# A change to a kernel

A Trainium2 kernel in raw Bass. Each change is traced through the code before it is run; then its result is given, and at the end why.

## The inputs

From the reference program:

~~~python
D_MODEL = 1024
BATCH = 1
SEQ = 512
DEPTH = 4
N_MIXERS = 3
EPS = 1e-6
CHUNK = 128
A_WIDTH = 2 * D_MODEL
A_GROUPS = 8
A_GROUP_DIM = A_WIDTH // A_GROUPS
HEAD_DIM = 128
B_HEADS = D_MODEL // HEAD_DIM
B_PATTERNS = ((128, 1), (512, 4), (2048, 16))
N_B_GROUPS = len(B_PATTERNS)
B_WIDTH = B_HEADS * HEAD_DIM
B_IN_WIDTH = 3 * N_B_GROUPS * B_WIDTH + B_WIDTH
ROPE_DIM = HEAD_DIM // 4
ROPE_THETA = 500000.0
POOL_SIZES = (2, 4, 8, 16)
N_POOL = len(POOL_SIZES)
C_WIDTH = 2 * D_MODEL
C_GROUP = C_WIDTH // N_POOL
N_A = (DEPTH + 2) // 3
N_B = (DEPTH + 1) // 3
N_C = DEPTH // 3
DEPTH_2 = 2
GRID_W = 64
CTX_LEN = 256
N_LAYERS_A = (DEPTH_2 + 2) // N_MIXERS
N_LAYERS_B = (DEPTH_2 + 1) // N_MIXERS
N_LAYERS_C = DEPTH_2 // N_MIXERS
N_MOD = 6
HEAD_DIM_2 = 64
N_HEADS = D_MODEL // (2 * HEAD_DIM_2)
V_HEAD_DIM = 2 * HEAD_DIM_2
Q_BLOCK = 128
ROPE_THETA_2 = 10000.0
D_FF = 4 * D_MODEL
HYENA_EMB_DIM = 33
HYENA_FILTER_ORDER = 64
HYENA_SHORT_WIDTH = 3
CONV_WIDTH = 31
def setup_inputs(seed=0):
    out = dict(first_inputs(seed))
    for name, value in second_inputs(seed + 1).items():
        if name != "x":
            out[name + "_2"] = value
    return out
def setup_inputs(seed=0):
    import zlib
    import numpy as np
    out = dict(_drawn_inputs(seed))
    spreads = {}
    factors = {'b_q_gain': 7.577,
     'b_k_gain': 6.677,
     'norm_mix_pre_2': 3.272,
     'norm_mix_post_2': 4.014,
     'norm_mlp_pre_2': 3.641,
     'norm_mlp_post_2': 4.183,
     'attn_lambda_2': 8.0,
     'attn_subln_2': 7.015,
     'hy_b_in_2': 5.621,
     'hy_b_short_2': 6.767,
     'hy_filt_freq_2': 5.085,
     'hy_b_out_2': 8.0}
    for name, (base, spread) in spreads.items():
        noise = np.random.default_rng([zlib.crc32(name.encode()), seed]).standard_normal(out[name].shape)
        drawn = base * np.exp(spread * noise) if base else spread * noise
        out[name] = jnp.asarray(drawn.astype(out[name].dtype))
    for name, factor in factors.items():
        out[name] = (out[name] * factor).astype(out[name].dtype)
    return out
~~~

## The kernel

This version passes the check below. Parts that the changes do not touch are left out, as marked.

~~~python
from contextlib import ExitStack
import numpy as np
import concourse.bass as bass
from concourse import mybir
F32 = mybir.dt.float32
F32R = mybir.dt.float32r
BF16 = mybir.dt.bfloat16
ALU = mybir.AluOpType
ACT = mybir.ActivationFunctionType
AX = mybir.AxisListType
P = 128
S = 512
D = 1024
KD = D // P
TT = S // P
# ... lines 16 to 18 left out
AW = 2 * D
# ... lines 20 to 30 left out
PACKS = [
    [("norm_gain", 4 * KD), ("a_v_gain", 2 * AW // P), ("c_scale", AW // P), ("b_q_gain", 3), ("b_k_gain", 3),
# ... lines 33 to 50 left out
class Signal:
    def __init__(self, sem, step, counted):
        self.sem, self.step, self.counted = sem, step, counted
        self.n, self.at = 0, {}
    def did(self, *event):
        self.n += self.step
        self.at[event] = self.n
        return self.sem, self.step
    def also(self, *event):
        self.at[event] = self.n
    def of(self, *event):
        return self.sem, (self.counted[event] if self.counted is not None else 1)
# ... lines 63 to 65 left out
    def then_inc(self, *a):
        return self
    def wait_ge(self, *a):
        return self
    def sem_inc(self, *a):
        return self
    def matmul(self, *a, **k):
        return self
# ... lines 74 to 90 left out
POST_ORDER = [1, 0, 3, 2, 5, 4, 7, 6]
BESIDE = [(fi, w) for fi in range(2) for w in range(2)]
def panels_of(I):
    src, at = [], {}
    def add(w, k0, n0, *name):
        at[name] = len(src)
        src.append(w.rearrange("(k p) n -> p k n", p=P)[:, k0:k0 + KD, n0:n0 + 256])
# ... lines 98 to 104 stand in the diff
                add(win, 0, q * 256, L, "u", q)
            for n in range(4):
                add(wout, half * KD, n * 256, L, "o", half, n)
    def mlp(L, l):
        for iq in range(4):
            for n in range(4):
                add(I["w_mlp_in_2"][l], 0, iq * D + n * 256, L, "i", iq, n)
# ... lines 112 to 123 left out
    for g in range(4):
        for n in range(2):
            add(I["c_w_in"][0], 0, g * 512 + n * 256, "C", "x", g, n)
        for n in range(2):
            add(I["c_w_in"][0], 0, AW + g * 512 + n * 256, "C", "z", g, n)
        at["C", "w", g] = len(src)
        src.append(I["c_w_grp"][0][g].rearrange("(k p) n -> p k n", p=P))
# ... lines 131 to 135 left out
        for part, name in enumerate("qkv"):
# ... lines 137 to 140 left out
    for m, part in H_PARTS:
# ... lines 142 to 145 left out
    return src, at
def setting(nc, ctx, I):
    E = Env()
# ... lines 149 to 153 left out
    E.x = sb("x", [P, KD, S])
    E.Yh, E.Yl = phase(("Yh", [P, KD, S], F32R), ("Yl", [P, KD, S], F32R))
    _, E.hdX = phase(("overYl7", [P, 2 * KD - 1, S], F32), ("hdX", [64, S], F32))
    E.fY, = phase(("fY", [P, 2 * KD, S], F32))
    E.wtH, _, E.pwH = phase(("wtH", [P, TT, 512], F32), ("overY1", [P, TT, S], F32), ("pwH", [P, 4, S], F32))
    sb("overY", [P, 2 * KD, S])
    E.Wr, = phase(("Wr", [P, SLOTS, 2048], F32))
    E.Wl = sb("Wl", [P, SLOTS, 2048], F32R)
    E.Wh = sb("Wh", [P, SLOTS, 2048], F32R)
    E.ones, E.ident = sb("ones", [P, P]), sb("ident", [P, P])
    E.PK = sb("PK", [P, NCOL])
    E.mod = sb("mod", [P, 112])
    E.GC = sb("GC", [P, 2, 5, KD])
    E.sc2 = sb("sc2", [P, KD, 2])
    E.eps = sb("eps", [P, 2])
    E.acc = sb("acc", [P, S])
    E.rc = sb("rc", [P, 2, TT])
    E.rs = sb("rs", [P, 2, S])
    E.sq = sb("sq", [P, 2, S])
    E.tmp = sb("tmp", [P, 4, S])
    E.ps = [ctx.enter_context(nc.psum_tensor(f"ps{b}", [P, S], F32)) for b in range(4)]
    E.psx = ctx.enter_context(nc.psum_tensor("psx", [P, 4, S], F32))
    E.psf = E.psx[:].rearrange("p b n -> p (b n)")
    E.tmpf = E.tmp[:].rearrange("p b n -> p (b n)")
    E.kspec = nc.dram_tensor("kspec", (2, TT, P, D), F32).ap()
    sb("line", [P, 16])
    with ExitStack() as over:
        E.Ah, E.Al = sb("Ah", [P, KD, S], F32R, over), sb("Al", [P, KD, S], F32R, over)
        E.stage, E.rows = phase(("stage", [P, TT, D], F32), ("rows", [P, 4, P], F32))
        E.vA, E.wsT, E.bA, E.szA, E.modw, E.macc, E.ssA, E.vst = phase(
            ("vA", [P, TT, AW], F32), ("wsT", [P, 8, P], F32), ("bA", [P, 8, P], F32), ("szA", [P, 2, S], F32),
            ("modw", [P, 2, 2, 512], F32), ("macc", [P, 512], F32), ("ssA", [P, 16], F32), ("vst", [P, 2, S], F32))
        E.QB, E.KB, E.VB, E.maskB, E.PB, E.ropeB, E.stB, E.PTB, E.szB = phase(
            ("QB", [P, 3, 2, S], F32), ("KB", [P, 3, 2, S], F32), ("VB", [P, 3, TT, 256], F32),
            ("maskB", [P, 4, 512], BF16), ("PB", [P, 2, 512], F32), ("ropeB", [32, 2, S], F32),
            ("stB", [P, B_UNITS, 4], F32), ("PTB", [P, 4, 512], F32), ("szB", [P, S], F32))
        E.xcC, E.s0C, E.s1C, E.Ch, E.Cl, E.szC, E.cntC = phase(
            ("xcC", [P, 2, S + 16], F32), ("s0C", [P, S + 16], F32), ("s1C", [P, S + 16], F32),
            ("Ch", [P, 4, S], F32R), ("Cl", [P, 4, S], F32R), ("szC", [P, 4, S], F32), ("cntC", [P, 4, S], F32))
        (E.QD1, E.KD1, E.VD1, E.QD0, E.KD0, E.VD0, E.Uh, E.Ul, E.PD, E.ropeD, E.stD, E.colF) = phase(
            ("QD1", [P, 2, S], F32), ("KD1", [P, 2, NK], F32), ("VD1", [P, TT + CT, 256], F32),
            ("QD0", [P, 2, S], F32), ("KD0", [P, 2, NK], F32), ("VD0", [P, TT + CT, 256], F32),
            ("Uh", [P, KD, CTX], F32R), ("Ul", [P, KD, CTX], F32R), ("PD", [P, 2, NK], F32),
            ("ropeD", [P, 2, S], F32), ("stD", [P, 24], F32), ("colF", [P, 16], F32))
        E.cst, E.xctx, E.csq, E.zF, E.kF, E.aF, E.hdF, E.w1F, E.w2F = phase(
            ("cst", [P, CT, D], F32), ("xctx", [P, KD, CTX], F32), ("csq", [P, 4, CTX], F32), ("zF", [33, S], F32),
            ("kF", [64, S], F32), ("aF", [64, S], F32), ("hdF", [64, 2, S], F32), ("w1F", [33, 64], F32), ("w2F", [64, 2, 64], F32))
        _, E.hsF, E.tabF = phase(("overD1", [P, 8, S], F32), ("hsF", [P, 2, 2, TT, 512], F32), ("tabF", [P, 2, TT, 256], F32))
        E.yt, = phase(("yt", [P, KD, S], F32))
        E.x0H, E.wH, _, E.uH = phase(("x0H", [P, KD, S], F32), ("wH", [P, KD, S], F32), ("over1", [P, 2, TT, 512], F32),
                                     ("uH", [P, 2, S + 2], F32))
    E.dlF, E.woF, E.decF, E.kcF = phase(("dlF", [P, D], F32), ("woF", [64, 2 * D], F32), ("decF", [P, 2, S], F32), ("kcF", [P, 2, 2, 512], F32))
    E.leave, = phase(("leave", [P, TT, D], F32))
    E.kS11, _, E.tabI, _, E.tabH, E.kS10, _, E.soH = phase(
        ("kS11", [P, 2, 2, 512], F32), ("overAh", [P, TT, S], F32), ("tabI", [P, 2, 2, 512], F32), ("over0", [P, TT + 2 * KD, S], F32),
        ("tabH", [P, 2, TT, 256], F32), ("kS10", [P, 2, 2, 512], F32), ("overu", [P, TT, 512], F32), ("soH", [P, 512], F32))
    _, E.sumH = phase(("over00", [P, 4 * KD + TT, S], F32), ("sumH", [P, 4, S], F32))
    E.kS0 = E.fY[:].rearrange("p (w h f) n -> p w h f n", w=2, h=2)[:, :, 1, :, :]
    E.p1D = E.rs[:].rearrange("p a n -> p (a n)")[:, 0:NK]
    E.rowA, E.sumA = E.rs[:, 1, 0:63], E.rs[:, 1, P:2 * P]
    E.wsr = E.vst[:].rearrange("p a n -> p (a n)").rearrange("p (g n) -> p g n", g=8)
    E.PT, E.gateB = (E.tmp, E.PTB), (E.sq[:, 0, :], E.szB[:])
    E.QD, E.KD, E.VD = (E.QD0, E.QD1), (E.KD0, E.KD1), (E.VD0, E.VD1)
    E.lamD = E.PD[:, 0, 0:256].rearrange("p (a n) -> p a n", a=4)
# ... lines 218 to 225 stand in the diff
def spectrum(E, n):
    t = (2, 10, 5, 13)[n]
    return E.fY[:, t:t + 3, :]
def back_bank(half, n):
    return n if half else (5, 7, 4, 6)[n]
def filtered(E, half, fi):
    return (E.kS10, E.kS11)[fi] if half else E.kS0[:, :, fi::2, :]
def pk(E, name, i):
    return E.PK[:, COL[name] + i:COL[name] + i + 1]
def shift(E, l, c, k, ctx=False):
# ... lines 236 to 238 left out
    E.signals = {n: Signal(s, step, counted and counted[n]) for n, (s, step) in sems.items()}
    E.T, E.X, E.HI, E.LO, E.A, E.V, E.G = (E.signals[n] for n in ("tile", "aux", "hi", "lo", "act", "dve", "pool"))
    E.RAW = [E.signals[f"raw{s}"] for s in range(SLOTS)]
    E.MODW = [E.signals["modw0"], E.signals["modw1"]]
    E.STK = [E.signals[f"stk{n}"] for n in range(4)]
# ... lines 244 to 247 left out
def sp_program(E, sp):
    LDX, T = E.signals["ld_x"], E.T
    for b in range(TT):
        sp.dma_start(E.stage[:, b, :], E.I["x"][0, b * P:(b + 1) * P, :]).then_inc(*LDX.did(b))
    for p, src in enumerate(E.panels):
# ... lines 253 to 255 left out
        sp.dma_start(E.Wr[:, s, :].rearrange("p (k n) -> p k n", k=src.shape[1]), src).then_inc(*E.RAW[s].did(p))
# ... lines 257 to 261 left out
def pool_program(E, pool):
    A, V, G, HI, LO, X = E.A, E.V, E.G, E.HI, E.LO, E.X
    x, tmp = E.x, E.tmp
    def split(p):
        s = p % SLOTS
        pool.wait_ge(*HI.of(p))
        for c in range(0, 2048, 512):
            part = slice(c, c + 512)
            last = pool.tensor_tensor(E.Wl[:, s, part], E.Wr[:, s, part], E.Wh[:, s, part].bitcast(F32), ALU.subtract)
        last.then_inc(*LO.did(p))
    def ahead(*name):
        p = E.at[name] + 2
        if p < len(E.panels):
            split(p)
    def norm(L, hi, lo, cols=S):
        for k in range(1, KD, 2):
            pool.wait_ge(*A.of("nh", L, k))
            pool.tensor_tensor(lo[:, k, :], tmp[:, k % 4, 0:cols], hi[:, k, :].bitcast(F32), ALU.subtract).then_inc(*G.did("h", L, k))
    def out(L, half):
        for n in range(4):
            ahead(L, "o", half, n)
    def mixer_a(L):
        norm(L, E.Ah, E.Al)
# ... lines 285 to 287 left out
        for n in range(8):
            ahead(L, "v", n)
        for half in range(2):
            for q in range(4 * half, 4 * half + 4):
                ahead(L, "z", q)
                ahead(L, "u", q)
            out(L, half)
    def mixer_b():
        norm("B", E.Ah, E.Al)
        for i in range(4):
            t = 0
            for g in range(3):
                for qk in range(2):
                    for f in range(2):
                        if t:
                            rope(i, t - 1)
                        if f == 0:
                            ahead("B", "qk", i, g, qk)
                        t += 1
            for g in range(3):
                ahead("B", "v", i, g)
                if g == 0:
                    rope(i, 11)
            ahead("B", "z", i)
# ... lines 312 to 321 left out
    def mixer_c():
        norm("C", E.Ah, E.Al)
        for g in range(4):
            for n in range(2):
                ahead("C", "x", g, n)
            for n in range(2):
                ahead("C", "z", g, n)
            ahead("C", "w", g)
            if g % 2:
                out("C", g // 2)
    def post(L, half=None):
# ... lines 333 to 336 left out
        if half is not None:
# ... lines 338 to 347 left out
    def attention():
        norm("D", E.Ah, E.Al)
        norm("U", E.Uh, E.Ul, CTX)
        for i in range(4):
            for name in "qkv":
                ahead("D", name, i)
# ... lines 354 to 361 left out
    def mlp(L, half=None):
        norm(L, E.Ah, E.Al)
        for iq in range(4):
            for n in range(4):
                ahead(L, "i", iq, n)
# ... lines 367 to 371 left out
    def hyena():
        norm("H", E.Ah, E.Al)
        def mirror(half, fi):
# ... lines 375 to 381 left out
            elif fi == 0:
# ... lines 383 to 396 left out
        for m, part in H_PARTS:
            ahead("H", "i", m, part)
# ... lines 399 to 425 left out
def pe_program(E, pe):
    T, X, A, V, G, LO = E.T, E.X, E.A, E.V, E.G, E.LO
    x, tmp, tmpf, sq, rc, rs, ones, ident, psx, psf = E.x, E.tmp, E.tmpf, E.sq, E.rc, E.rs, E.ones, E.ident, E.psx, E.psf
    Ah, Al, Yh, Yl = E.Ah, E.Al, E.Yh, E.Yl
    bank = [E.ps[b][:] for b in range(4)] + [psx[:, b, :] for b in range(4)]
    emptied = {}
    def into(b):
        if b in emptied:
            pe.wait_ge(*emptied[b])
    def begin(*name):
        pe.wait_ge(*LO.of(E.at[name]))
        return E.at[name]
    def used(p):
        T.also("used", p)
    def mm3(o, ah, al, bh, bl, first, last):
        pe.matmul(o, ah, bh, start=first, stop=False)
        pe.matmul(o, ah, bl, start=False, stop=False)
        return pe.matmul(o, al, bh, start=False, stop=last)
    def part(W, p, k, c0, c1, kt):
        return W[:, p % SLOTS, :].rearrange("p (k n) -> p k n", k=kt)[:, k, c0:c1]
    def tile_f(p, n, hi, lo, b, event, emptied_by, ready=None, kt=KD, cols=S):
        into(b)
        for k in range(kt):
            if ready:
                pe.wait_ge(*ready(k))
            m = mm3(bank[b][:, 0:cols], part(E.Wh, p, k, n * P, n * P + P, kt), part(E.Wl, p, k, n * P, n * P + P, kt),
                    hi[:, k, :], lo[:, k, :], k == 0, k == kt - 1)
        m.then_inc(*T.did(*event))
        emptied[b] = emptied_by
    def tile_t(p, pair, hi, lo, b, event, emptied_by):
        into(b)
        for j, t in enumerate(pair):
            for k in range(KD):
                m = mm3(bank[b][:, j * 256:(j + 1) * 256], hi[:, k, t * P:(t + 1) * P], lo[:, k, t * P:(t + 1) * P],
                        part(E.Wh, p, k, 0, 256, KD), part(E.Wl, p, k, 0, 256, KD), k == 0, k == KD - 1)
        m.then_inc(*T.did(*event))
        emptied[b] = emptied_by
    def first_f(L, p, banks, events, emptied_by):
        for b in banks:
            into(b)
        for k in range(KD):
            pe.wait_ge(*A.of("nh", L, k))
            for f, b in enumerate(banks):
                pe.matmul(bank[b], part(E.Wh, p, k, f * P, f * P + P, KD), Ah[:, k, :], start=(k == 0), stop=False)
                pe.matmul(bank[b], part(E.Wl, p, k, f * P, f * P + P, KD), Ah[:, k, :], start=False, stop=False)
            pe.wait_ge(*h_ready(L)(k))
            for f, b in enumerate(banks):
                m = pe.matmul(bank[b], part(E.Wh, p, k, f * P, f * P + P, KD), Al[:, k, :], start=False, stop=(k == KD - 1))
# ... lines 474 to 494 stand in the diff
        return lambda k: V.of(L, "y", half, k)
    def awake(n):
        into(5)
        for _ in range(n):
            pe.matmul(bank[5][:, 0:P], ident[:], ones[:], start=True, stop=True)
    def rms_sum(src, o, event, cols=S, classes=False):
        for t in range(cols // P):
            tokens = by_token(src)[:, t] if classes else src[:, t * P:(t + 1) * P]
# ... lines 503 to 508 left out
    def norm_sums(L, before):
        into(6)
# ... lines 511 to 513 left out
        emptied[6] = A.of("rsq", L)
        into(7)
# ... lines 516 to 518 left out
        emptied[7] = V.of("nt", L, 7)
        awake(7)
    def square_sum(k, event):
        for q in range(TT):
            m = pe.matmul(psx[32 * q:32 * q + 32, 2, 0:P], ones[:, 0:32], sq[:, k % 2, q * P:(q + 1) * P], start=(k == 0), stop=(k == KD - 1))
        m.then_inc(*X.did(*event))
    def root_spread(L):
        into(7)
# ... lines 527 to 530 left out
        emptied[7] = V.of("nt", L, 7)
    def out(L, half, done=0, beside_tile=None):
# ... lines 533 to 542 left out
    def preamble():
# ... lines 544 to 546 left out
        for k in range(KD):
            b = k % 4
            into(b)
            for t in range(TT):
                m = pe.transpose(bank[b][:, t * P:(t + 1) * P], E.stage[:, t, k * P:(k + 1) * P], ident[:])
            m.then_inc(*X.did("x_t", k))
            emptied[b] = V.of("x", k)
# ... lines 554 to 558 left out
        emptied[6] = A.of("rsq", "A0")
        pe.wait_ge(*E.signals["ld_rows"].of(sum(len(p) for p in PACKS) - 1))
        off = 0
        for n, p in enumerate(PACKS):
            r = sum(c for _, c in p)
# ... lines 564 to 566 left out
        emptied[4] = V.of("PK")
# ... lines 568 to 570 left out
    def mixer_a(L, j, before):
        if before:
            norm_sums(L, before)
        def mod_sum(nb):
            whos = (0, 1) if j == 0 and nb < 4 else (0,)
            if nb == 0:
                into(5)
            for who in whos:
                pe.wait_ge(*V.of("mac", L, nb, who))
                t = E.szA[:, 0, :] if who else E.macc[:]
                row = nb + 12 * who
                for r in range(4):
                    m = pe.matmul(psx[32 * r:32 * r + 32, 1, 0:P], E.rowA[:, 31 - row:63 - row], t[:, r * P:(r + 1) * P], start=(row == 0), stop=(row == 11))
                m.then_inc(*X.did("modsum", L, nb, who))
        def mod_turn(f):
            if f:
                pe.wait_ge(*V.of("modrow", L))
                pe.transpose(psx[:, 1, P:2 * P], E.sumA, ident[:]).then_inc(*X.did("modturn", L))
                emptied[5] = V.of("mod", L)
            else:
# ... lines 591 to 603 stand in the diff
            b = 2 + g // 4
            into(4 + b)
            m = pe.transpose(psx[:, b, (g % 4) * P:(g % 4) * P + P], E.wsr[:, g, :], ident[:])
            if g % 4 == 3:
                m.then_inc(*X.did(L, "wsT", g // 4))
                emptied[4 + b] = V.of(L, "wsT", g // 4)
        for half in range(2):
            for q in range(4 * half, 4 * half + 4):
                p = begin(L, "z", q)
                for f in range(2):
                    tile_f(p, f, Ah, Al, 2 + f, (L, "z", q, f), A.of(L, "z", q, f))
                    if q + f == 0:
                        mod_sum(3)
                used(p)
                for f in range(2):
                    into(4 + 2 * f)
# ... lines 620 to 623 left out
                    emptied[4 + 2 * f] = V.of(L, "mixr", q, f)
                p = begin(L, "u", q)
                for f in range(2):
                    tile_f(p, f, Ah, Al, f, (L, "u", q, f), V.of(L, "yu", q, f))
                used(p)
                if q < 7:
                    mod_sum(q + 4)
# ... lines 631 to 633 left out
    def mixer_b():
        QB, KB, VB, PB = E.QB, E.KB, E.VB, E.PB
        norm_sums("B", "A0")
        def ssq(i, t):
            r = t % 2
            into(4 + r)
            pe.wait_ge(*A.of("B", "sq", i, t))
            pe.matmul(psx[:, r, :], ones[:], sq[:, r, :], start=True, stop=True).then_inc(*X.did("B", "ssq", i, t))
            emptied[4 + r] = A.of("B", "sqrt", i, t)
        def qk(i, t):
            g, w, f = t // 4, t // 2 % 2, t % 2
            if f:
                p = E.at["B", "qk", i, g, w]
# ... lines 647 to 650 left out
            elif i or t >= 2:
                tile_f(p, f, Ah, Al, t % 3, ("B", "qk", i, t), A.of("B", "cp", i, t))
# ... lines 653 to 656 left out
        def value(i, n):
            g, u = n // 2, n % 2
            p = E.at["B", "v", i, g] if u else begin("B", "v", i, g)
            event = ("B", "v", i, g, u)
            tile_t(p, (2 * u, 2 * u + 1), Ah, Al, u, event, (V if g else A).of(*event))
            if u:
                used(p)
        def gate(i, f):
            p = E.at["B", "z", i] if f else begin("B", "z", i)
            tile_f(p, f, Ah, Al, f, ("B", "z", i, f), A.of("B", "zc", i, f))
            if f:
                used(p)
        def scores(i, u):
            hh, r = u // 4, u % 4
            b, c0 = 4 + u % 2, u % 4 * P
            into(b)
            if r == 0:
                pe.wait_ge(*G.of("B", "rope", i, 10 + hh))
            for q in range(4):
                t = max(q - 1, 0)
                pe.matmul(bank[b][32 * q:32 * q + 32, 0:256], QB[:, 0, hh, c0 + 32 * q:c0 + 32 * q + 32], near_keys(KB[:, 0, hh, :], t), start=True, stop=True)
            for g in (1, 2):
                m = pe.matmul(bank[b][:, (g + 1) * P:(g + 2) * P], QB[:, g, hh, c0:c0 + P], KB[:, g, hh, c0:c0 + P], start=True, stop=True)
            m.then_inc(*X.did("B", "s", i, u))
            emptied[b] = V.of("B", "sc", i, u)
        def flip(i, u):
            b = 6 + u % 2
            into(b)
            pe.wait_ge(*V.of("B", "pn", i, u))
            for n in range(4):
                m = pe.transpose(bank[b][:, n * P:(n + 1) * P], PB[:, u % 2, n * P:(n + 1) * P], ident[:])
            m.then_inc(*X.did("B", "flip", i, u))
            emptied[b] = A.of("B", "fe", i, u)
        def far(i, u):
            hh, r = u // 4, u % 4
            if r == 0:
                into(2 + hh)
# ... lines 694 to 697 left out
            for g in (1, 2):
                pe.matmul(bank[2 + hh][:, r * P:(r + 1) * P], VB[:, g, r, hh * P:(hh + 1) * P], E.PT[hh][:, r, (g + 1) * P:(g + 2) * P],
                          start=(r == 0 and g == 1), stop=False)
        def close(i, hh):
            for q in range(4):
                for c in range(2 if q else 1):
                    t = max(q - 1, 0) + c
                    m = pe.matmul(near(bank[2 + hh], q), VB[:, 0, t, hh * P:(hh + 1) * P], E.PT[hh][:, :, c * P + 32 * q:c * P + 32 * q + 32],
                                  start=False, stop=(q == 3 and c == 1))
            m.then_inc(*X.did("B", "pv", i, hh))
            emptied[2 + hh] = V.of("B", "yz", i, hh)
# ... lines 709 to 715 left out
        def part_out(c, k0, k1):
            p = E.at["B", "o", 0, c // 2]
            if c % 2 == 0 and k0 == 0:
                begin("B", "o", 0, c // 2)
            for k in range(k0, k1):
                if k == 0:
                    into(c)
                pe.wait_ge(*V.of("B", "y", 0, k))
                m = mm3(bank[c], part(E.Wh, p, k, c % 2 * P, c % 2 * P + P, KD), part(E.Wl, p, k, c % 2 * P, c % 2 * P + P, KD), Yh[:, k, :], Yl[:, k, :],
                        k == 0, k == KD - 1)
            if k1 == KD:
                m.then_inc(*T.did("B", "o", 0, c))
                emptied[c] = V.of("B", "o", 0, c)
        for i in range(4):
# ... lines 730 to 733 left out
            value(i, 0)
            ssq(i, 11)
            value(i, 1)
            for n in range(B_UNITS):
                if n < 4:
                    value(i, n + 2)
                elif n % 2 == 0:
# ... lines 741 to 747 left out
                elif n == 5:
# ... lines 749 to 751 left out
                elif n == 6:
# ... lines 753 to 759 left out
        for c in range(3):
            part_out(c, 7, 8)
            if c == 1:
                used(E.at["B", "o", 0, 0])
        tile_f(E.at["B", "o", 0, 1], 1, Yh, Yl, 3, ("B", "o", 0, 3), V.of("B", "o", 0, 3))
        used(E.at["B", "o", 0, 1])
        out("B", 0, 2)
    def mixer_c():
        norm_sums("C", "B")
        for g in range(4):
            for part_, by in (("x", "xc"), ("z", "z")):
                for n in range(2):
# ... lines 772 to 776 left out
                    for f in range(2):
                        c = 2 * n + f
                        tile_f(p, f, Ah, Al, c, ("C", part_, g, c), A.of("C", by, g, c))
# ... lines 780 to 829 left out
        emptied[b] = A.of("F", "odd" if e else "even", half, fi, w)
    def post(L, last, half=None):
# ... lines 832 to 841 left out
        emptied[7] = V.of("pt", L, 6)
# ... lines 843 to 854 left out
        emptied[6] = A.of("rsq", {"D": "M0", "M0": "H", "H": "M1"}[L])
# ... lines 856 to 863 left out
    def attention():
        norm_sums("D", "A3")
        hd = E.hdX[:].rearrange("p (i e) -> p e i", e=2)
        def tile(i, s):
# ... lines 868 to 879 left out
            elif s == 3:
                p = begin("D", "k", i)
                into(b)
                for f in range(2):
                    for k in range(KD):
                        if i + f == 0:
                            pe.wait_ge(*h_ready("U")(k))
# ... lines 887 to 964 left out
        def filt(half, t, r):
# ... lines 966 to 971 left out
            pe.matmul(bank[3], lhs, E.woF[:, r * D + c0:r * D + c0 + 512], start=True, stop=True).then_inc(*X.did("F", "w", half, t, r))
# ... lines 973 to 1009 left out
    def mlp(L, last, half=None):
# ... lines 1011 to 1026 left out
    def hyena():
# ... lines 1028 to 1039 left out
        def forward(half, fi, b0):
# ... lines 1041 to 1044 left out
            for w in range(2):
                for e in range(2):
                    b = b0 + 2 * w + e
                    into(b)
                    for k in (2 * e, 2 * e + 1):
                        m = pe.matmul(bank[b], E.tabH[:, w, k, fi * P:(fi + 1) * P], wt[:, k, :], start=(k == 2 * e), stop=(k == 2 * e + 1))
                    emptied[b] = V.of("H", "pre" if e else "ys", half, fi)
            m.then_inc(*X.did("H", "f", half, fi))
        def back(half, n, b):
            into(b)
            for e in range(2):
                for w in range(2):
                    for fi in range(2):
                        m = pe.matmul(bank[b][:, e * 256:(e + 1) * 256], filtered(E, half, fi)[:, e, w, n * P:(n + 1) * P],
                                      E.tabI[:, w, fi, e * 256:(e + 1) * 256], start=(w + fi == 0), stop=(w + fi == 2))
            m.then_inc(*X.did("H", "b", half, n))
            emptied[b] = V.of("H", "y", 0, 4 * half + n)
        nb = 0
        for m, part_ in H_PARTS:
# ... lines 1064 to 1066 left out
            else:
                for f in range(2):
                    tile_f(p, f, Ah, Al, (nb + f) % 4, ("H", "i", m, part_, f), A.of("H", "u", m, part_, f))
# ... lines 1070 to 1092 left out
    def output():
        for q in range(2):
            pe.wait_ge(*V.of("px", "M1", 4 * q + 2))
            pe.wait_ge(*G.of("px", "M1", 4 * q + 3))
            for t in range(TT):
                b = (4, 5, 6, 3, 0, 1, 2, 7)[4 * q + t]
                into(b)
                for k in range(4):
                    m = pe.transpose(bank[b][:, k * P:(k + 1) * P], x[:, 4 * q + k, t * P:(t + 1) * P], ident[:])
# ... lines 1102 to 1121 left out
def act_program(E, act):
    T, X, A, V, G, HI, RAW, MODW, STK = E.T, E.X, E.A, E.V, E.G, E.HI, E.RAW, E.MODW, E.STK
    x, tmp, tmpf, sq, rc, rs, psx, psf, ps, eps, acc = E.x, E.tmp, E.tmpf, E.sq, E.rc, E.rs, E.psx, E.psf, E.ps, E.eps, E.acc
    Yh = E.Yh
    I = E.I
    def split(p):
        s = p % SLOTS
        act.wait_ge(*RAW[s].of(p))
        act.activation(E.Wh[:, s, :], E.Wr[:, s, :], ACT.Copy).then_inc(*HI.did(p))
    def ahead(*name):
        p = E.at[name] + 2
        if p < len(E.panels):
            split(p)
# ... lines 1135 to 1142 left out
    def root(L, summed, cols=S):
        act.wait_ge(*X.of("summed", summed))
        act.activation(rs[:, 0, 0:cols], psx[:, 1 if L == "U" else 2, 0:cols], ACT.Sqrt, bias=eps[:, 0:1], scale=1.0 / D).then_inc(*A.did("rsq", L))
    def norm(L, hi, free, bias=None, summed=True, cols=S, half=None):
        if summed and L != "A0":
            root(L, summed, P)
        elif not summed and L != "U":
# ... lines 1150 to 1152 left out
        for k in range(KD):
            t = tmp[:, k % 4, 0:cols]
            act.wait_ge(*V.of("nt", L, k))
            if bias and k % 2:
                act.activation(hi[:, k, :], t, ACT.Identity, bias=bias(k)).then_inc(*A.did("nh0", L, k))
                act.activation(t, t, ACT.Identity, bias=bias(k)).then_inc(*A.did("nh", L, k))
            elif bias:
                act.activation(hi[:, k, :], t, ACT.Identity, bias=bias(k)).then_inc(*A.did("nh", L, k))
            else:
                act.activation(hi[:, k, :], t, ACT.Copy).then_inc(*A.did("nh", L, k))
        if half is not None:
            halves(half, 3)
    def out(L, half, squares, src, before):
        for n in range(4):
# ... lines 1167 to 1171 left out
            if squares:
                for f in range(2):
# ... lines 1174 to 1177 left out
                    act.activation(sq[:, c % 2, :], src[:, c, :], ACT.Square).then_inc(*A.did(L, "osq", c))
# ... lines 1179 to 1181 left out
            ahead(L, "o", half, n)
            if beside and n == 2:
                root("U", "U", CTX)
    def context(n):
        for k in range(4 * n, 4 * n + 4):
# ... lines 1187 to 1189 left out
            act.activation(E.csq[:, k % 4, :], E.xctx[:, k, :], ACT.Square).then_inc(*A.did("U", "csq", k))
    def preamble():
# ... lines 1192 to 1201 left out
        for k in range(KD):
# ... lines 1203 to 1205 left out
            act.activation(sq[:, k % 2, :], x[:, k, :], ACT.Square).then_inc(*A.did("xsq", k))
# ... lines 1207 to 1214 left out
    def mixer_a(L, j, before, y_before):
        ssA = E.ssA
# ... lines 1217 to 1221 left out
        act.dma_start(E.bA[:].rearrange("p g n -> p (g n)"),
                      I["a_b_s"][j].rearrange("g i -> (g i)").partition_broadcast(P)).then_inc(*E.signals["ld_a"].did(L, "bs"))
        norm(L, E.Ah, before, summed=None if before else L)
        if not before:
            condition()
        def mod_load(nb, kp):
            src = I["w_mod_2"][j].rearrange("(k p) n -> p k n", p=P)[:, 2 * kp:2 * kp + 2, nb * 512:nb * 512 + 512]
# ... lines 1229 to 1257 stand in the diff
                mod_load(q + 4, 0)
                mod_load(q + 4, 1)
                for f in range(2):
                    act.wait_ge(*T.of(L, "z", q, f))
                    if q:
                        act.wait_ge(*V.of(L, "szr", q - 1, f))
                    elif f == 0:
                        act.wait_ge(*X.of("modsum", L, 3, 0 if j else 1))
                    act.activation(E.szA[:, f, :], ps[2 + f][:], ACT.Silu).then_inc(*A.did(L, "z", q, f))
                ahead(L, "z", q)
                if q == 7 and L == "A3":
                    load_context()
                mod_load(q + 4, 2)
                mod_load(q + 4, 3)
# ... lines 1272 to 1277 left out
                ahead(L, "u", q)
# ... lines 1279 to 1283 left out
    def mixer_b():
# ... lines 1285 to 1291 left out
        norm("B", E.Ah, "A0", summed=None)
# ... lines 1293 to 1298 left out
        def qk(i, t):
# ... lines 1300 to 1302 left out
            elif i:
                act.wait_ge(*V.of("B", "y", 0, 2 * (i - 1)))
            act.activation(sq[:, t % 2, :], ps[t % 3][:], ACT.Square).then_inc(*A.did("B", "sq", i, t))
            if t >= 3:
                act.wait_ge(*V.of("B", "qk", i, t - 3))
            elif i:
                act.wait_ge(*X.of("B", "pv", i - 1, 0))
            act.activation(tmp[:, t % 3, :], ps[t % 3][:], ACT.Copy).then_inc(*A.did("B", "cp", i, t))
            if t % 2 == 0:
                ahead("B", "qk", i, t // 4, t // 2 % 2)
        def value(i, u):
            act.wait_ge(*T.of("B", "v", i, 0, u))
            for r in (2 * u, 2 * u + 1):
                for q in range(4):
                    m = act.activation(E.VB[32 * r:32 * r + 32, 0, q, :], ps[u][32 * q:32 * q + 32, r % 2 * 256:r % 2 * 256 + 256], ACT.Copy)
            m.then_inc(*A.did("B", "v", i, 0, u))
        def exp(i, u):
            act.wait_ge(*V.of("B", "nm", i, u))
            act.activation(PB[:, u % 2, :], PB[:, u % 2, :], ACT.Exp, bias=stB[:, u, 1:2], scale=scale,
                           accum_out=stB[:, u, 2:3]).then_inc(*A.did("B", "exp", i, u))
# ... lines 1323 to 1330 left out
        def gate_in(i, f):
# ... lines 1332 to 1334 left out
            elif i:
# ... lines 1336 to 1346 left out
        for i in range(4):
# ... lines 1348 to 1353 left out
            ahead("B", "v", i, 0)
            sqrt(i, 11)
            value(i, 0)
            value(i, 1)
            for n in range(B_UNITS):
# ... lines 1359 to 1363 left out
                if n in (1, 3):
                    ahead("B", "v", i, (n + 1) // 2)
                if n == 5:
                    ahead("B", "z", i)
# ... lines 1368 to 1377 left out
    def mixer_c():
# ... lines 1379 to 1381 left out
        norm("C", E.Ah, "B", summed=None)
        for g in range(4):
            for n in range(2):
                for c in (2 * n, 2 * n + 1):
# ... lines 1386 to 1389 left out
                    if c == 2 * n:
                        ahead("C", "x", g, n)
# ... lines 1392 to 1395 left out
            for n in range(2):
                for c in (2 * n, 2 * n + 1):
# ... lines 1398 to 1401 left out
                    if c == 2 * n:
                        ahead("C", "z", g, n)
            for c in range(4):
# ... lines 1405 to 1408 left out
                if c == 1:
                    ahead("C", "w", g)
# ... lines 1411 to 1425 left out
    def post(L, last, half=None):
# ... lines 1427 to 1430 left out
        for i, k in enumerate(POST_ORDER):
# ... lines 1432 to 1434 left out
            act.activation(sq[:, i % 2, :], x[:, k, :], ACT.Square).then_inc(*A.did("psq", L, i))
# ... lines 1436 to 1451 left out
    def attention():
# ... lines 1453 to 1476 left out
        def exp(g, r):
# ... lines 1478 to 1484 left out
            act.activation(p1D if r else PD[:, g % 2, :], psf[:, 2 * S * r:2 * S * r + NK], ACT.Exp, bias=stD[:, o + 2 + r:o + 3 + r], scale=0.125,
                           accum_out=stD[:, o + 4 + r:o + 5 + r]).then_inc(*A.did("D", "exp", g, r))
# ... lines 1487 to 1497 left out
        for n in range(D_UNITS + 3):
# ... lines 1499 to 1514 left out
            if 1 <= n <= D_UNITS and (n - 1) % TT == 3:
# ... lines 1516 to 1519 left out
                act.activation(sq[:, 0, :], ps[2][:], ACT.Square).then_inc(*A.did("D", "hs", h))
# ... lines 1521 to 1533 left out
    def mlp(L, l, summed, last, half=None):
# ... lines 1535 to 1585 left out
        for m, part in H_PARTS:
# ... lines 1587 to 1659 left out
def dve_program(E, dve):
    T, X, A, V, G, MODW = E.T, E.X, E.A, E.V, E.G, E.MODW
    x, tmp, sq, rc, rs, psx, psf, ps, eps, acc, mod, GC, yt = (
        E.x, E.tmp, E.sq, E.rc, E.rs, E.psx, E.psf, E.ps, E.eps, E.acc, E.mod, E.GC, E.yt)
# ... lines 1664 to 1674 left out
    def root(L, cols=S):
# ... lines 1676 to 1678 left out
    def norm(L, gain, hi, lo, summed=True, src=x, cols=S, bias=None):
# ... lines 1680 to 1689 left out
        def low(k):
            dve.wait_ge(*A.of("nh", L, k))
# ... lines 1692 to 1695 left out
        for k in range(KD):
            if k >= 4 and k % 2:
                dve.wait_ge(*G.of("h", L, k - 4))
            t, a, b = tmp[:, k % 4, 0:cols], src[:, k, :], r
# ... lines 1700 to 1704 left out
    def out_x(L, half, final, beside_tile=None):
# ... lines 1706 to 1708 left out
        for c in range(8):
# ... lines 1710 to 1716 left out
            if final:
                square(L, c)
# ... lines 1719 to 1722 left out
    def square(L, c):
        dve.wait_ge(*A.of(L, "osq", c))
        dve.wait_ge(*(V.of("acc1", L, c - 1) if c else V.of("acc0", L)))
        dve.tensor_tensor(acc[:], acc[:], sq[:, c % 2, :], ALU.add).then_inc(*V.did("acc1", L, c))
    def out_y(L, half, bias=None, add=None, squares=True):
# ... lines 1728 to 1730 left out
        for c in range(8):
# ... lines 1732 to 1736 left out
            elif bias:
# ... lines 1738 to 1740 left out
            if squares:
                square(L, c)
        if squares:
            V.also("acc", L)
    def low(src, k, hi_done, event):
        dve.wait_ge(*hi_done)
        dve.tensor_tensor(Yl[:, k, :], src, Yh[:, k, :].bitcast(F32), ALU.subtract).then_inc(*V.did(*event))
# ... lines 1748 to 1763 left out
    def mixer_a(L, j, layer, before):
        vA, wsT, bA, szA, ssA, vst, macc, modw = E.vA, E.wsT, E.bA, E.szA, E.ssA, E.vst, E.macc, E.modw
# ... lines 1766 to 1768 left out
        norm(L, lambda k: pk(E, "norm_gain", layer * KD + k), E.Ah, E.Al, not before)
        dve.memset(ssA[:, 0:4], 0.0).then_inc(*V.did("ss0", L))
# ... lines 1771 to 1774 left out
        def mod_use(nb, kp):
            whos = (0, 1) if j == 0 and nb < 4 else (0,)
            dve.wait_ge(*MODW[kp % 2].of(L, nb, kp))
            for r in range(2):
                k = 2 * kp + r
                w = modw[:, kp % 2, r, :]
                for who in whos:
                    t = szA[:, 0, :] if who else macc[:]
                    if k == 0:
                        if nb:
                            dve.wait_ge(*X.of("modsum", L, nb - 1, who if nb <= 4 and j == 0 and who else 0))
                        dve.tensor_scalar(t, w, E.sc2[:, k, who:who + 1], None, ALU.mult).then_inc(*V.did("mac", L, nb, who, k))
                    else:
                        dve.wait_ge(*V.of("mac", L, nb, who, k - 1))
                        dve.scalar_tensor_tensor(t, w, E.sc2[:, k, who:who + 1], t, ALU.mult, ALU.add).then_inc(*V.did("mac", L, nb, who, k))
# ... lines 1790 to 1812 stand in the diff
        rv = ssA[:, 12:16]
        dve.wait_ge(*A.of(L, "vrms"))
        dve.reciprocal(rv, rv).then_inc(*V.did(L, "rv"))
        dve.wait_ge(*V.of(L, "rv"))
        for half in range(2):
            for q in range(4 * half, 4 * half + 4):
                for f in range(2):
                    dve.wait_ge(*(X.of(L, "mix", q - 1, f) if q else X.of(L, "wsT", 1)))
                    dve.tensor_tensor(vst[:, f, :].rearrange("p (t n) -> p t n", t=TT), vA[:, :, q * 256 + f * P:q * 256 + f * P + P],
                                      rv.rearrange("p (t a) -> p t a", a=1).to_broadcast([P, TT, P]), ALU.mult).then_inc(*V.did(L, "vs", q, f))
                for kp in range(4):
                    mod_use(q + 4, kp)
# ... lines 1825 to 1843 left out
    def modulation(L, j, c):
# ... lines 1845 to 1850 left out
        elif c == 1:
# ... lines 1852 to 1857 left out
    def mixer_b():
# ... lines 1859 to 1861 left out
        norm("B", lambda k: pk(E, "norm_gain", KD + k), E.Ah, E.Al, False)
# ... lines 1863 to 1865 left out
        def rest(i, t):
# ... lines 1867 to 1879 left out
            elif i and t == 0:
# ... lines 1881 to 1886 left out
        def value(i, n):
            g, u = n // 2, n % 2
            dve.wait_ge(*T.of("B", "v", i, g, u))
            dve.tensor_copy(VB[:, g, 2 * u:2 * u + 2, :], ps[u][:].rearrange("p (t n) -> p t n", t=2)).then_inc(*V.did("B", "v", i, g, u))
        def scores(i, u):
# ... lines 1892 to 1894 left out
            elif i:
# ... lines 1896 to 1912 left out
        for i in range(4):
# ... lines 1914 to 1918 left out
            for n in range(B_UNITS):
                if n < 4:
                    value(i, n + 2)
# ... lines 1922 to 1926 left out
    def mixer_c():
# ... lines 1928 to 1931 left out
        norm("C", lambda k: pk(E, "norm_gain", 2 * KD + k), E.Ah, E.Al, False)
        dve.wait_ge(*E.signals["ld_c"].of())
        dve.wait_ge(*V.of("pads"))
        for g in range(4):
            for c in range(4):
                r = c % 2
                src = xcC[:, r, :]
                for step in range(g + 1):
# ... lines 1940 to 1942 left out
                    dve.tensor_tensor(dst[:, 16:], src[:, 16:], src[:, 16 - sh:16 + S - sh], ALU.add).then_inc(*V.did())
                    src = dst
                dve.wait_ge(*V.now())
                dve.tensor_tensor(tmp[:, c, :], src[:, 16:], cntC[:, g, :], ALU.mult).then_inc(*V.did())
# ... lines 1947 to 2193 left out
        for m, part in H_PARTS:
# ... lines 2195 to 2257 left out
def build(nc, I, out):
    with ExitStack() as ctx:
        E = setting(nc, ctx, I)
        E.out = out
        sems = {n: (ctx.enter_context(nc.semaphore(n)), step) for n, step in SIGNALS}
        E.pins = ctx.enter_context(nc.semaphore("pins"))
# ... lines 2264 to 2271 left out
        signals(E, sems, {n: s.at for n, s in E.signals.items()})
# ... lines 2273 to 2344 left out
~~~

## The check

Each version is built for the chip and then run in the instruction-level simulator with its race detector on. The run must end, and the outputs must be finite and agree with the reference within bounds. A version can fail by a data race, a semaphore race, a deadlock, NaN or inf, wrong values, a read of memory that it has not written, or a refusal by the build. The simulator fills memory that was never written with NaN and refuses most reads of bytes that still belong to an earlier tile.

## Change 1, to the kernel above

~~~diff
--- before.py
+++ after.py
@@ -98,7 +98,8 @@
     def mixer_a(L, j):
         win, wout = I["a_w_in"][j], I["a_w_out"][j]
         for n in range(8):
-            add(win, 0, AW + n * 256, L, "v", n)
+            at[L, "v", n] = len(src)
+            src.append(win.rearrange("(k p) n -> p k n", p=P)[:, n % 2 * TT:n % 2 * TT + TT, AW + n // 2 * 512:AW + n // 2 * 512 + 512])
         for half in range(2):
             for q in range(4 * half, 4 * half + 4):
                 add(win, 0, 2 * AW + q * 256, L, "z", q)
@@ -218,8 +219,6 @@
     E.panels, E.at = panels_of(I)
     E.I = I
     return E
-def v_bank(n, u):
-    return 2 * u if n == 0 else 2 * ((n + 1) % 2) + u
 D_FIRST = [0, 1, 2, 4, 3, 5, 6, 7]
 def d_bank(i, s):
     return (0, 1, 3, 2, 7, 3, 7, 3)[s] if i == 0 else 3
@@ -474,21 +473,40 @@
                 if k == KD - 1:
                     m.then_inc(*T.did(*events[f]))
                     emptied[b] = emptied_by[f]
-    def first_t(L, p):
+    def wide_tiles(L, n, p):
+        m, h = n // 2, n % 2
         for t in range(TT):
-            into(t)
-        for k in range(KD):
-            pe.wait_ge(*A.of("nh", L, k))
+            if h == 0:
+                into(t)
+            for k in range(TT):
+                a = 4 * h + k
+                w = (part(E.Wh, p, k, 0, S, TT), part(E.Wl, p, k, 0, S, TT))
+                r = mm3(bank[t], Ah[:, a, t * P:(t + 1) * P], Al[:, a, t * P:(t + 1) * P], w[0], w[1], a == 0, a == KD - 1)
+            if h:
+                r.then_inc(*T.did(L, "v", m, t))
+                emptied[t] = V.of(L, "v", m, t)
+            elif t == 1:
+                yield
+            elif t == 3:
+                r.then_inc(*T.did(L, "vh", m))
+    def first_wide(L, n, p):
+        for t in range(TT):
+            if n == 0:
+                into(t)
+        for k in range(TT):
+            a = 4 * n + k
+            pe.wait_ge(*A.of("nh", L, a))
             for t in range(TT):
                 for W in (E.Wh, E.Wl):
-                    pe.matmul(bank[t][:, 0:256], Ah[:, k, t * P:(t + 1) * P], part(W, p, k, 0, 256, KD), start=(k == 0 and W is E.Wh), stop=False)
-            pe.wait_ge(*h_ready(L)(k))
+                    pe.matmul(bank[t], Ah[:, a, t * P:(t + 1) * P], part(W, p, k, 0, S, TT), start=(a == 0 and W is E.Wh), stop=False)
+            pe.wait_ge(*h_ready(L)(a))
             for t in range(TT):
-                m = pe.matmul(bank[t][:, 0:256], Al[:, k, t * P:(t + 1) * P], part(E.Wh, p, k, 0, 256, KD), start=False, stop=(k == KD - 1))
-                if k == KD - 1 and t % 2:
-                    m.then_inc(*T.did(L, "v", 0, t // 2))
-        for t in range(TT):
-            emptied[t] = V.of(L, "v", 0, t // 2)
+                m = pe.matmul(bank[t], Al[:, a, t * P:(t + 1) * P], part(E.Wh, p, k, 0, S, TT), start=False, stop=(a == KD - 1))
+                if a == KD - 1:
+                    m.then_inc(*T.did(L, "v", 0, t))
+                    emptied[t] = V.of(L, "v", 0, t)
+            if a == TT - 1:
+                m.then_inc(*T.did(L, "vh", 0))
     def h_ready(L):
         return lambda k: (G if k % 2 else V).of("h", L, k)
     def y_ready(L, half):
@@ -591,13 +609,11 @@
                 mod_sum(11)
         for n in range(8):
             p = begin(L, "v", n)
-            if n == 0:
-                first_t(L, p)
+            if n < 2:
+                first_wide(L, n, p)
             else:
-                for u in range(2):
-                    tile_t(p, (2 * u, 2 * u + 1), Ah, Al, v_bank(n, u), (L, "v", n, u), V.of(L, "v", n, u))
-                    if n % 2 + u == 0:
-                        mod_sum(n // 2 - 1)
+                for _ in wide_tiles(L, n, p):
+                    mod_sum(n // 2 - 1)
             used(p)
         pe.wait_ge(*G.of("cm", L))
         for g in range(8):
@@ -1229,29 +1245,30 @@
             if nb or kp >= 2:
                 act.wait_ge(*V.of("modr", L, *((nb, kp - 2) if kp >= 2 else (nb - 1, kp + 2))))
             act.dma_start(E.modw[:, kp % 2, :, :], src).then_inc(*MODW[kp % 2].did(L, nb, kp))
-        for n in range(8):
-            q = n % 2
-            if n < 2:
-                mod_load(0, 2 * n)
-            if n == 0:
-                mod_load(0, 1)
-            for u in range(2):
-                b = v_bank(n, u)
-                act.wait_ge(*T.of(L, "v", n, u))
-                if n >= 2:
-                    act.wait_ge(*V.of("ss", L, n - 2))
-                for jj in range(2):
-                    t = 2 * u + jj
-                    if n + u:
-                        act.wait_ge(*A.of(L, "vq", n if u else n - 1, (2 * u + jj - 2) % 4))
-                    act.activation(sq[:, jj, 0:256], ps[b][:, jj * 256:(jj + 1) * 256] if n else ps[b + jj][:, 0:256], ACT.Square,
-                                   accum_out=ssA[:, 4 + 4 * q + t:5 + 4 * q + t]).then_inc(*A.did(L, "vq", n, t))
-                if n and u == 0:
-                    mod_load(n // 2, 2 * q + 1)
-                elif 0 < n < 7:
-                    mod_load((n + 1) // 2, 2 * (1 - q))
-            ahead(L, "v", n)
-        act.wait_ge(*V.of("ss", L, 7))
+        def square(m, t):
+            act.wait_ge(*T.of(L, "v", m, t))
+            if m >= 2:
+                act.wait_ge(*V.of("ss", L, m - 2))
+            if m + t >= 2 or m:
+                act.wait_ge(*A.of(L, "vq", m if t >= 2 else m - 1, (t - 2) % 4))
+            act.activation(sq[:, t % 2, :], ps[t][:], ACT.Square, accum_out=ssA[:, 4 + 4 * (m % 2) + t:5 + 4 * (m % 2) + t]).then_inc(*A.did(L, "vq", m, t))
+        def mod_next(n):
+            if n < 16:
+                mod_load(n // 4, n % 4)
+        mod_next(0)
+        mod_next(1)
+        for m in range(TT):
+            mod_next(4 * m + 2)
+            ahead(L, "v", 2 * m)
+            mod_next(4 * m + 3)
+            square(m, 0)
+            square(m, 1)
+            mod_next(4 * m + 4)
+            ahead(L, "v", 2 * m + 1)
+            square(m, 2)
+            square(m, 3)
+            mod_next(4 * m + 5)
+        act.wait_ge(*V.of("ss", L, 3))
         act.activation(ssA[:, 12:16], ssA[:, 0:4], ACT.Sqrt, bias=eps[:, 0:1], scale=1.0 / AW).then_inc(*A.did(L, "vrms"))
         for half in range(2):
             for q in range(4 * half, 4 * half + 4):
@@ -1790,23 +1807,21 @@
                     if k == KD - 1:
                         V.also("mac", L, nb, who)
             V.also("modr", L, nb, kp)
-        for n in range(8):
-            q = n % 2
-            for u in range(2):
-                b = v_bank(n, u)
-                dve.wait_ge(*T.of(L, "v", n, u))
-                dve.wait_ge(*A.of(L, "vq", n, 2 * u + 1))
-                for jj in range(2):
-                    dve.tensor_scalar(vA[:, 2 * u + jj, n * 256:(n + 1) * 256], ps[b][:, jj * 256:(jj + 1) * 256] if n else ps[b + jj][:, 0:256], 1.0, None,
-                                      ALU.mult).then_inc(*V.did(L, "v", n, u))
-                if u:
-                    dve.wait_ge(*(V.of("ss", L, n - 1) if n else V.of("ss0", L)))
-                    dve.tensor_tensor(ssA[:, 0:4], ssA[:, 0:4], ssA[:, 4 + 4 * q:8 + 4 * q], ALU.add).then_inc(*V.did("ss", L, n))
-                if n:
-                    mod_use(n // 2, 2 * q + u)
-                elif u:
-                    mod_use(0, 0)
-                    mod_use(0, 1)
+        def value(m, t):
+            dve.wait_ge(*T.of(L, "v", m, t))
+            dve.wait_ge(*A.of(L, "vq", m, t))
+            dve.tensor_scalar(vA[:, t, m * S:(m + 1) * S], ps[t][:], 1.0, None, ALU.mult).then_inc(*V.did(L, "v", m, t))
+        for m in range(TT):
+            mod_use(m, 0)
+            mod_use(m, 1)
+            value(m, 0)
+            mod_use(m, 2)
+            value(m, 1)
+            mod_use(m, 3)
+            value(m, 2)
+            value(m, 3)
+            dve.wait_ge(*(V.of("ss", L, m - 1) if m else V.of("ss0", L)))
+            dve.tensor_tensor(ssA[:, 0:4], ssA[:, 0:4], ssA[:, 4 + 4 * (m % 2):8 + 4 * (m % 2)], ALU.add).then_inc(*V.did("ss", L, m))
         for g in range(2):
             dve.wait_ge(*X.of(L, "wsT", g))
             dve.tensor_copy(wsT[:, 4 * g:4 * g + 4, :].rearrange("p g n -> p (g n)"), psx[:, 2 + g, :]).then_inc(*V.did(L, "wsT", g))
~~~

### Trace

1. Hunks in order.
   - `panels_of`: each "v" panel becomes 4 k-blocks by 512 columns instead of 8 by 256.
   - `v_bank` is deleted.
   - PE: `first_t` is replaced by `first_wide` and the generator `wide_tiles`, on banks 0 to 3 at full width, with the new T event "vh".
   - PE loop in `mixer_a`: n = 0, 1 call `first_wide`; n = 2..7 call `wide_tiles` and run `mod_sum` at its yields.
   - ACT: `square(m, t)` and `mod_next(n)` touch `sq`, `ssA[4:12]`, `modw` and MODW.
   - DVE: `value(m, t)` reads `ps[t]` and writes `vA`; `mod_use` is reordered; "ss" now has indices 0..3.

2. Panel shape. `win` has 1024 rows, so 8 k-blocks. Panel n takes blocks `n % 2 * 4` to +4 and columns 2048 + (n//2)*512. For n = 0: blocks 0-3, columns 2048:2560. For n = 7: blocks 4-7, columns 3584:4096. That is 4*512 = 2048 elements, one slot. The load views the slot with `k=src.shape[1]` = 4, and the PE reads with `kt=TT` = 4 and columns `0:S`. Both views agree. The elementwise hi and lo splits do not depend on layout.

3. Does every accumulation group open once and close once? In `first_wide`, a = 4n + k. Start is set only at a = 0 with `W is E.Wh`, and stop at a = 7 on the Al product. Trip n = 0 covers a = 0..3, n = 1 covers 4..7, with no start in between. In `wide_tiles`, a = 4h + k; `a == 0` starts in the even panel and `a == KD - 1` stops in the odd one. Each bank holds a single group of 512 fp32, 2 KiB, exactly one bank. Between an even and an odd panel the PE issues only `mod_sum`, which writes `psx[..., 1, ...]`, bank 5. A `first_mm` there clears only bank 5's bits, by the Trainium skill on PSUM, so the open groups in banks 0-3 survive.

4. Operand readiness. `first_wide` waits `A.of("nh", L, a)` before Ah and `h_ready(L)(a)` before Al; n = 0 waits for 0..3 and n = 1 for 4..7. From panel 2 on all eight have been waited for on this queue. The weights are guarded by `begin`, which waits for LO.

5. Is `used(p)` still truthful for half panels? It records the present T count. Even panels need an increment on their last matmul, otherwise the slot would be declared free too early. `first_wide` gives `T.did(L, "vh", 0)` to the t = 3 Al matmul at a = 3. `wide_tiles` reaches `elif t == 3: r.then_inc(*T.did(L, "vh", m))`. Odd panels end with T ("v", m, 3). Matmuls complete in program order, as the Trainium skill says of TensorE, so each count covers its whole panel.

6. Generator trips. With h = 0 it yields once, at t = 1, so n = 2, 4, 6 give `mod_sum(0)`, `(1)`, `(2)`. With h = 1 the `if h:` branch takes every t and nothing yields, but the `for` still runs all tiles. The removed condition `n % 2 + u == 0` gave the same three calls. `mod_sum(3)` remains at z with q + f = 0.

7. PSUM hand-over. Tile t of group m: PE increments T ("v", m, t) on the last matmul into bank t; ACT `square` waits for it; DVE `value` waits for it and for `A.of(L, "vq", m, t)`; the next even panel calls `into(t)` with `emptied[t] = V.of(L, "v", m, t)`. The three engines therefore take bank t in turn. During m = 0, T ("v", 0, 0) fires at a = 7 after bank 0's last product while PE continues in banks 1-3: different banks. The later z and u tiles use banks 2, 3, 0, 1 and inherit V ("v", 3, t).

8. ACT's scratch. `sq[:, t % 2, :]` is now 512 wide. At m = 0 the waits are: t = 0, 1 none; t = 2, 3 on vq(0, 0), vq(0, 1). At m = 2: t = 0 on vq(1, 2), t = 1 on vq(1, 3), t = 2 on vq(2, 0). Each names the previous write of that half. Could columns 256:512 still have a reader on the first write? Those readers are in the same calls that read columns 0:256: `square_sum` takes q = 0..3 across the full width and the DVE `square` takes the full row. Both precede the norm sums that feed the norm, and `T.of(L, "v", 0, 0)` follows that norm. The exact waits in `preamble` are left out.

9. `ssA`. `square(m, t)` writes column 4 + 4(m%2) + t; m = 2 waits `V.of("ss", L, 0)`, m = 3 waits ss 1. DVE's sum for m follows `value(m, 3)`, which waited vq(m, 3), hence all four columns. It also waits ss m-1, or ss0 for m = 0. The final root waits `V.of("ss", L, 3)`, the new last index. Printed lines hold no remaining wait on ss 7 or v 7.

10. `modw` loads. Calls give 0, 1; then 2, 3, 4, 5; 6..9; 10..13; 14, 15, with 16 and 17 suppressed. All sixteen are loaded once, in order, and `mod_load(4, 0)` follows, waiting modr(3, 2). DVE consumes (m, 0..3) in the same order. Load n waits for use n-2, so each MODW semaphore has one load in flight.

11. Can these waits close a cycle? Trip m = 0: ACT load 2 waits `mod_use(0, 0)`, which has no modsum wait and precedes `value(0, 0)`. Load 3 waits `mod_use(0, 1)`, also before any value. After squares 0 and 1, load 4 waits `mod_use(0, 2)`, which needs `value(0, 0)`, satisfied by square 0. Load 5 waits `mod_use(0, 3)`, behind `value(0, 1)`, satisfied likewise.
    Trip m = 1: load 6 waits `mod_use(1, 0)`, which waits modsum 0. PE reaches that in panel 2 after t = 0, 1. It needs LO of panel 2, split by ACT in `ahead(L, "v", 0)`, V v(0, 0) and v(0, 1), and mac 0 from `mod_use(0, 3)`, whose load 3 was issued. All lie behind. Trip m = 3 has the same shape: load 14 needs modsum 2 in panel 6, split at ahead 4.

12. Panel look-ahead moved earlier on ACT: `ahead(L, "v", 2m)` now precedes `square(m, 0)`. It needs the raw DMA of panel 2m+2. The SP wait lines and SLOTS are left out. Even if the slot required `used(2m)`, PE finishes panel 2m with V v(m-1, 0..3), whose squares ACT has done, and mac m-1. `ahead(2m+1)` at worst needs panel 2m+1 complete; its LO came from ahead(2m-1) in the previous trip, and the PE half h = 1 has no `into`. No cycle forms.

13. Data into `vA`: `vA[:, t, m * S:(m + 1) * S]` covers 0:2048 over m = 0..3 for each token tile, the same layout that `vs` reads. That read follows `V.of(L, "rv")`, behind every value on DVE. The 512-wide moving operand is the maximum allowed, and ACT and DVE each read one PSUM input. Space does not grow.

14. Weighing. No printed path fails. The riskiest new access is the reuse of an even panel's slot while its group is still open, closed by `r.then_inc(*T.did(L, "vh", m))`; next is the moved `mod_use(m, 0)` wait, closed by the yield at t = 1. What remains is hidden use of `v_bank`, `first_t` or old event indices. The forecast is a pass.

Verdict before the run: it passes the check (chance of passing: 89 in 100).

### Result

The version passed the check. It also gave the right result on a Trainium2 chip.

## Why change 1 passed

A near version failed with a data race:

~~~text
RaceCondition: Single-core race (core 0)
WRITE(Wr) without proper synchronization with prior op WRITE(Wr) that updates raw0 to 16, but this WRITE only waited on raw0 >= 0. Both are SDMA packets (numbered per (queue, engine) ring, over the whole run, in the order their producers registered them): prior is packets on HWDGE queue of SP (qSPDynamicHW) engines 0,1,2,3,4,5,6,7,8,9,10,11,12,13,14,15 (#4 on engine 0); current is packets on HWDGE queue of SP (qSPDynamicHW) engines 0,1,2,3,4,5,6,7,8,9,10,11,12,13,14,15 (#7 on engine 0): same ring (engine 0), but no packet from #4 up to (not including) #7 carries DMB or WB, and a bit on the lat [cut]
[cut]
~~~

From that version to this one:

~~~diff
--- before.py
+++ after.py
@@ -488,4 +488,6 @@
             elif t == 1:
                 yield
+            elif t == 3:
+                r.then_inc(*T.did(L, "vh", m))
     def first_wide(L, n, p):
         for t in range(TT):
@@ -504,4 +506,6 @@
                     m.then_inc(*T.did(L, "v", 0, t))
                     emptied[t] = V.of(L, "v", 0, t)
+            if a == TT - 1:
+                m.then_inc(*T.did(L, "vh", 0))
     def h_ready(L):
         return lambda k: (G if k % 2 else V).of("h", L, k)
~~~

The easiest place to break was reuse of a `Wr`/`Wh`/`Wl` slot after an even "v" panel. Its four k-blocks leave all four accumulation groups open, so no tile event fires there. `used(p)` adds no increment: `T.also("used", p)` stores whatever count T already has. The code therefore decides the case: the count stored for an even panel covers its matmuls only if one of them increments T. The passing version does this with `m.then_inc(*T.did(L, "vh", 0))` at `a == TT - 1`, and with `r.then_inc(*T.did(L, "vh", m))` at t = 3. The rest follows from matmuls completing in program order, which the Trainium skill's TensorE page states.

The near version lacks both lines. Panel 0 of the first mixer then stores T's count from before its matmuls (zero, as far as printed lines show), and panels 2, 4 and 6 store the count left by the odd panel before them. The message reports a write of `Wr` that waited only on `raw0 >= 0`, against a prior write that takes `raw0` to 16. That fits a slot 0 reload with no real wait behind panel 0. Packets #4 and #7 are likely panels 0 and 3, after the four `stage` loads. SP's wait lines are left out. The skill's DMA page agrees that one queue does not order two DMAs.

The trace in hindsight. The forecast was right. Step 5 decided it: it asked whether `used(p)` stays truthful for half panels and closed on the two "vh" increments, the very lines that the near version lacks. Step 14 ranked that slot reuse first. One detail in step 11 is false: "It needs LO of panel 2, split by ACT". ACT's `split` writes `Wh` and raises HI; LO is raised by Pool's subtract after `HI.of(p)`. The no-cycle finding survives. Step 3 also misplaces `mod_sum`: the PE issues it at the yield after t = 1, inside the even panel and not between the panels; it still writes only bank 5, so the finding holds. Step 12 rested on the left-out SP waits and on SLOTS, and step 8 partly on the left-out preamble waits. The pass settles those doubts for the simulator, along with the fear of a hidden use of `v_bank` or `first_t`; the chip run gave the right result.

To carry over. When a change splits an accumulation group over two weight panels, and slot release reuses the current semaphore count, check that the panel which closes no group still carries an increment on its last matmul.
